# A change to a kernel

A Trainium2 kernel in raw Bass. Each change is traced through the code before it is run; then its result is given, and at the end why.

## The inputs

From the reference program:

~~~python
D_MODEL = 1024
BATCH = 1
SEQ = 256
DEPTH = 1
CHUNK = 64
N_LEFT_CHUNKS = 8
BAND = (N_LEFT_CHUNKS + 1) * CHUNK
ATT_HEADS = 8
HEAD_DIM = 64
ATT_WIDTH = ATT_HEADS * HEAD_DIM
MAX_REL = 128
SGU_BLOCK = 128
SGU_GROUPS = 8
SGU_WIDTH = 512
SGU_GROUP_DIM = SGU_WIDTH // SGU_GROUPS
IN_WIDTH = 3 * ATT_WIDTH + 2 * SGU_WIDTH
N_BRANCHES = 2
N_EXPERTS = 32
TOP_K = 4
D_EXPERT = D_MODEL
SWIGLU_LIMIT = 7.0
SWIGLU_ALPHA = 1.702
EXPERT_BLOCK = 256
N_MOD = 6
EPS = 1e-6
kernel_name = "hybrid_chunk_attn_gmlp_moe_block"
_drawn_inputs = setup_inputs
def setup_inputs(seed: int = 0) -> dict:
    key = jax.random.key(seed)
    ks = jax.random.split(key, 26)
    L, D = DEPTH, D_MODEL
    def nrm(k, shape, scale):
        return jax.random.normal(k, shape, jnp.float32) * scale
    return {
        "x": nrm(ks[0], (BATCH, SEQ, D), 1.0),
        "c": nrm(ks[1], (BATCH, D), 1.0),
        "w_ada": nrm(ks[2], (L, D, N_MOD * D), D ** -0.5),
        "b_ada": nrm(ks[3], (L, N_MOD * D), 0.02),
        "g_pre_mix": 1.0 + nrm(ks[4], (L, D), 0.05),
        "g_post_mix": 1.0 + nrm(ks[5], (L, D), 0.05),
        "w_in": nrm(ks[6], (L, D, IN_WIDTH), D ** -0.5),
        "rel_bias": nrm(ks[7], (L, ATT_HEADS, 2 * MAX_REL + 1), 0.5),
        "sgu_ln_g": 1.0 + nrm(ks[8], (L, SGU_WIDTH), 0.05),
        "sgu_ln_b": nrm(ks[9], (L, SGU_WIDTH), 0.02),
        "w_spatial": nrm(ks[10], (L, SGU_GROUPS, SGU_BLOCK, SGU_BLOCK), 0.5 * SGU_BLOCK ** -0.5),
        "b_spatial": 1.0 + nrm(ks[11], (L, SGU_GROUPS, SGU_BLOCK), 0.1),
        "w_branch_a": nrm(ks[12], (L, ATT_WIDTH, D), ATT_WIDTH ** -0.5),
        "w_branch_b": nrm(ks[13], (L, SGU_WIDTH, D), SGU_WIDTH ** -0.5),
        "w_gate": nrm(ks[14], (L, D, N_BRANCHES * D), D ** -0.5),
        "b_gate": nrm(ks[15], (L, N_BRANCHES * D), 0.02),
        "w_out": nrm(ks[16], (L, D, D), D ** -0.5),
        "g_pre_ffn": 1.0 + nrm(ks[17], (L, D), 0.05),
        "g_post_ffn": 1.0 + nrm(ks[18], (L, D), 0.05),
        "w_router": nrm(ks[19], (L, D, N_EXPERTS), D ** -0.5),
        "b_router": nrm(ks[20], (L, N_EXPERTS), 0.01),
        "w_gate_up": nrm(ks[21], (L, N_EXPERTS, D, 2 * D_EXPERT), D ** -0.5),
        "b_gate_up": nrm(ks[22], (L, N_EXPERTS, 2 * D_EXPERT), 0.02),
        "w_down": nrm(ks[23], (L, N_EXPERTS, D_EXPERT, D), D_EXPERT ** -0.5),
        "b_down": nrm(ks[24], (L, N_EXPERTS, D), 0.02),
    }
def setup_inputs(seed=0):
    import zlib
    import numpy as np
    out = dict(_drawn_inputs(seed))
    spreads = {}
    factors = {'b_gate': 4.127, 'b_gate_up': 6.096, 'b_down': 8.0, 'sgu_ln_g': 3.2, 'sgu_ln_b': 3.494}
    for name, (base, spread) in spreads.items():
        noise = np.random.default_rng([zlib.crc32(name.encode()), seed]).standard_normal(out[name].shape)
        drawn = base * np.exp(spread * noise) if base else spread * noise
        out[name] = __import__('jax').numpy.asarray(drawn.astype(out[name].dtype))
    for name, factor in factors.items():
        out[name] = (out[name] * factor).astype(out[name].dtype)
    return out
~~~

## The kernel

This version passes the check below. Parts that the changes do not touch are left out, as marked.

~~~python
from contextlib import ExitStack
import concourse.bass as bass
from concourse import mybir
ALU = mybir.AluOpType
ACT = mybir.ActivationFunctionType
F32 = mybir.dt.float32
I32 = mybir.dt.int32
BF16 = mybir.dt.bfloat16
AX = mybir.AxisListType
P = 128
TOK, D = 256, 1024
TT = TOK // P
KD = D // P
AW = 512
KA = AW // P
HEADS, HD = 8, 64
# ... lines 17 to 19 left out
NEXP, TOPK = 32, 4
F = 1024
TB = 64
NARROW = 32
NBLK = TOK // TB
BR = 256
NBR = F // BR
LIMIT, ALPHA, EPS = 7.0, 1.702, 1e-6
NEG = -1e30
TAKEN, FILLER = -3e38, 3e38
RANK, COUNT = 2 * NEXP, 4 * NEXP
BW = 3 * P
# ... lines 32 to 40 stand in the diff
IN_COL = {"q": 0, "k": AW, "v": 2 * AW, "u": 3 * AW, "vv": 4 * AW}
FIXED = 4
RUN = (NEXP - FIXED) // 4
RUN_RANK = (3 * RUN, 0, 2 * RUN, RUN)
def bias_rows_of(slot, hh):
    return slice(64 * slot + 32 * hh, 64 * slot + 32 * hh + NBR)
def page_of(name, part=0, half=0):
    return [n for n, pg in enumerate(PAGES) if pg[1:] == (name, part, half)][0]
def consumed(n):
    who, name, i, _ = PAGES[n]
    if who == "dve":
        return "dve_page", sum(1 for pg in PAGES[:n + 1] if pg[0] == "dve")
    if name in ("ba", "bb"):
# ... lines 54 to 60 stand in the diff
                  g_post_ffn, w_router, b_router, w_gate_up, b_gate_up, w_down, b_down, out):
    with ExitStack() as ctx:
        def sb(name, shape, dt=F32):
# ... lines 64 to 66 left out
        def sem(name):
            return ctx.enter_context(nc.semaphore(name))
# ... lines 69 to 75 left out
        vv = part(at5 + 2048, TT * AW).rearrange("p (t w) -> p t w", t=TT)
        ws = part(at5 + 3072, GROUPS * P).rearrange("p (g s) -> p g s", g=GROUPS)
        at6 = 6 * PAGE
        qT = part(at6, KA * TOK).rearrange("p (m t) -> p m t", m=KA)
        kT = part(at6 + 1024, KA * TOK).rearrange("p (m t) -> p m t", m=KA)
# ... lines 81 to 88 left out
        hT = part(at8 + 2048, KD * TOK).rearrange("p (k t) -> p k t", k=KD)
# ... lines 90 to 92 left out
        scale = part(at8 + 9216, D)
# ... lines 94 to 102 left out
        dhi_w = page(10).rearrange("p (k d) -> p k d", k=4)
# ... lines 104 to 106 left out
        acc = h_sb
        gain2 = sb("gain2", [P, D])
        ident = sb("ident", [P, P])
        ones = sb("ones", [P, P])
# ... lines 111 to 118 left out
        key_add, place_rank, key, key_T, larger, at_place, at_place_T = [grids[:, n, :] for n in range(7)]
# ... lines 120 to 127 left out
        before = work[:, 2432:2432 + P]
# ... lines 129 to 148 left out
        small = sb("small", [P, 352])
# ... lines 150 to 155 left out
        rms = small[:, 52:60]
        rstd = small[:, 60:68]
# ... lines 158 to 160 left out
        nmax = small[:, 88:92].rearrange("p (b s) -> p b s", b=2)
        psm = small[:, 92:96].rearrange("p (b s) -> p b s", b=2)
        prc = small[:, 96:100].rearrange("p (b s) -> p b s", b=2)
        eps_col = small[:, 100:101]
        b_rt = small[:, 104:136]
        mix_gain = small[:, 136:144]
# ... lines 167 to 172 stand in the diff
        r1 = small[:, 344:352]
        wr_shift_sum = small[:, 296:328]
        expert_rank = small[0:NEXP, 136:137]
        UP, TOKS, TURN = (0, 1), 2, 3
        pp = psum("pp", [P, 4, 512])
# ... lines 178 to 181 left out
        s_page = [sem(f"s_page{i}") for i in range(RING)]
        s_dve_page, s_split, s_qsplit = sem("s_dve_page"), sem("s_split"), sem("s_qsplit")
        s_x, s_c, s_ws, s_bm = sem("s_x"), sem("s_c"), sem("s_ws"), sem("s_bm")
        s_modrows, s_colrows, s_colT, s_cols = sem("s_modrows"), sem("s_colrows"), sem("s_colT"), sem("s_cols")
        s_ln, s_bs, s_wr = sem("s_ln"), sem("s_bs"), sem("s_wr")
        s_brow, s_bfill, s_brows, s_bias, s_bmask = (sem("s_brow"), sem("s_bfill"), sem("s_brows"),
# ... lines 188 to 193 stand in the diff
        s_wsm = sem("s_wsm")
        s_ssx, s_xr, s_xhat, s_xT = sem("s_ssx"), sem("s_xr"), sem("s_xhat"), sem("s_xT")
        s_mixcol, s_hTa, s_hTv = sem("s_mixcol"), sem("s_hTa"), sem("s_hTv")
        s_proj, s_projev = sem("s_proj"), sem("s_projev")
# ... lines 198 to 210 left out
        s_gates, s_bd, s_zero = sem("s_gates"), sem("s_bd"), sem("s_zero")
        s_dve, s_ordered = sem("s_dve"), sem("s_ordered")
        s_act = sem("s_act")
# ... lines 214 to 220 stand in the diff
        s_gfree = sem("s_gfree")
        s_gu, s_glu, s_lin, s_sig = sem("s_gu"), sem("s_glu"), sem("s_lin"), sem("s_sig")
        s_tmp, s_actv, s_aT, s_aTev = sem("s_tmp"), sem("s_actv"), sem("s_aT"), sem("s_aTev")
        s_y, s_ysb = sem("s_y"), sem("s_ysb")
# ... lines 225 to 233 left out
        dn_v = w_down[0].rearrange("e (g p r) n -> e p g (r n)", p=P, r=2)
# ... lines 235 to 248 left out
        def page_k(n, k):
            cols = D if PAGES[n][1] in ("ada", "wo", "ba", "bb") else AW
            return page(n % RING)[:, k * cols:(k + 1) * cols]
        def page_landed(eng, n):
            eng.wait_ge(s_page[n % RING], 16 * (n // RING + 1))
        def page_free(eng, n):
# ... lines 255 to 261 stand in the diff
        @block.sync
        def _(sp):
            def small_loads(n):
# ... lines 265 to 273 stand in the diff
                if n == 10:
                    sp.dma_start(ln_g, sgu_ln_g[0:1, :].to_broadcast([P, AW])).then_inc(s_ln, 16)
                    sp.dma_start(ln_b, sgu_ln_b[0:1, :].to_broadcast([P, AW])).then_inc(s_ln, 16)
                    for r in range(2):
                        sp.dma_start(bsb[HD * r:HD * r + HD, :, :],
                                     bs_v[r:r + 1].to_broadcast([HD, KA, P])).then_inc(s_bs, 16)
                if n == 14:
                    sp.dma_start(scale, g_pre_ffn[0:1, :].to_broadcast([P, D])).then_inc(s_gain[2], 16)
# ... lines 282 to 291 left out
            for n in range(len(PAGES)):
                small_loads(n)
                if n == page_of("gate", 3):
                    sp.wait_ge(s_sgu, KA // 2)
                    load_gu(1, 1, 1)
                if n == page_of("wo", 0):
                    sp.wait_ge(s_zero, 2)
                    for j in range(2):
                        sp.dma_start(y_sb[j * TB:j * TB + NEXP, :],
# ... lines 301 to 308 stand in the diff
                                 src[:, 2:4, :]).then_inc(s_page[n], 16)
                    continue
                if n == page_of("q"):
                    for half, signal in enumerate((s_qsplit, s_page[n])):
                        cols = slice(half * TOK, (half + 1) * TOK)
                        sp.dma_start(page(n).rearrange("p (k n) -> p k n", k=KD)[:, :, cols],
                                     src[:, :, cols]).then_inc(signal, 16)
                    continue
                sp.dma_start(page(n % RING).rearrange("p (k n) -> p k n", k=src.shape[1]),
                             src).then_inc(s_page[n % RING], 16)
# ... lines 319 to 326 stand in the diff
            load_gu(0, 0, 0)
            sp.wait_ge(s_pv, HEADS)
            load_gu(1, 1, 2)
            page_free(sp, page_of("ba"))
# ... lines 331 to 336 left out
            page_free(sp, page_of("wo", 1))
            load_gu(1, 1, 0)
            sp.wait_ge(s_spill, 16 * TT)
            sp.wait_ge(s_x1p, 2 * TT)
            sp.wait_ge(s_sqx, 2 * TT)
            sp.wait_ge(s_hm, 2 * TT)
# ... lines 343 to 349 stand in the diff
            def count_blocks(e):
                nb = sp.value_load(nblk_i[0:1, bass.ds(e, 1)], min_val=1, max_val=NBLK)
                sp.reg_add(done, done, nb)
                return sp.snap(done, min_val=1, max_val=NEXP * NBLK)
            total = count_blocks(0)
            dhi_expert = sp.alloc_register("sp_dhi_expert")
            sp.reg_mov(dhi_expert, 1)
            with sp.Fori(0, NEXP // 2 - 1) as i:
                for slot in range(2):
                    last_e = sp.snap(dhi_expert, min_val=0, max_val=NEXP - 1)
                    total = sp.snap(done, min_val=1, max_val=NEXP * NBLK)
                    sp.wait_ge(s_gfree, total * 3)
                    e = sp.value_load(expert_i[0:1, bass.ds(i * 2 + (2 + slot), 1)], min_val=0, max_val=NEXP - 1)
# ... lines 363 to 378 stand in the diff
                for half in range(2):
                    sp.wait_ge(s_yo, 2 * t + half + 1)
                    cols = slice(half * 512, half * 512 + 512)
# ... lines 382 to 384 left out
        def _(pool):
            g = nc.gpsimd
            g.memset(ident[:], 0.0).then_inc(s_pool, 1)
            g.memset(ones[:], 1.0).then_inc(s_pool, 1)
# ... lines 389 to 404 left out
            pool.wait_ge(s_bfill, 1)
            g.tensor_copy(brow_back[:, 0:BW - 1], brow[:, 0:BW - 1][:, ::-1]).then_inc(s_bfill, 1)
            g.memset(brow_back[:, BW - 1:BW], 0.0).then_inc(s_bfill, 1)
# ... lines 408 to 417 stand in the diff
            g.memset(bias[0:HD, :, 0:HD], NEG).then_inc(s_bmask, 1)
            for t in range(TT):
                pool.wait_ge(s_lnn, t + 1)
                pool.wait_ge(s_ln, 32)
                g.tensor_tensor(vv[:, t, :], vv[:, t, :], ln_g, ALU.mult).then_inc(s_lng, 1)
                pool.wait_ge(s_lng, t + 1)
                g.tensor_tensor(vv[:, t, :], vv[:, t, :], ln_b, ALU.add).then_inc(s_lnd, 1)
            pool.wait_ge(s_mod_v, 3)
            pool.dma_start(gain2_dram[:, :], gain2[0:1, :]).then_inc(s_gspill, 16)
            for m in range(KD):
                pool.wait_ge(s_mg, m + 1)
                g.tensor_tensor(mergedT[:, m, :], gates[:, m, :], gates[:, KD + m, :],
                                ALU.add).then_inc(s_merged, 1)
# ... lines 431 to 441 left out
            for e in range(FIXED):
                ins = g.memset(key_add[:, e:e + 1], 1e4 * (FIXED - e))
            ins.then_inc(s_places, 1)
            for t in range(TT):
                for half in range(2):
                    cols = slice(half * 512, half * 512 + 512)
                    pool.wait_ge(s_x1, 2 * t + half + 1)
                    g.tensor_tensor(h_sb[:, t, cols], x_sb[:, t, cols], scale[:, cols], ALU.mult).then_inc(s_hm, 1)
                for half in range(2):
                    cols = slice(half * 512, half * 512 + 512)
                    pool.wait_ge(s_hr, 2 * t + half + 1)
                    g.tensor_tensor(h_sb[:, t, cols], h_sb[:, t, cols], shift[:, cols], ALU.add).then_inc(s_h2, 1)
        @block.scalar
        def _(act):
# ... lines 456 to 470 left out
            a.activation(rms[:, 0:2], ssq[:, 0:2], ACT.Sqrt, scale=1.0 / D, bias=eps_col).then_inc(s_ssx, 1)
            act.wait_ge(s_xr, 1)
            for t in range(TT):
                a.activation(x_hat[:, t, :], x_sb[:, t, :], ACT.Copy, scale=rstd[:, t:t + 1]).then_inc(s_xhat, 1)
            bank = 0
            def evac(dst, func, n_banks=1, **kw):
                nonlocal bank
                act.wait_ge(s_proj, bank + 1)
                a.activation(dst, pp[:, bank % 4, :], func, **kw).then_inc(s_projev, 1)
                bank += 1
            def heads(buf, b):
# ... lines 482 to 495 stand in the diff
                nonlocal bank
# ... lines 497 to 502 stand in the diff
                evac(heads(ybT, b), ACT.Gelu)
            evac_col(shift_col)
            act.wait_ge(s_adasum, 4)
            a.copy(shift, po[:, 0:2, :].rearrange("p b n -> p (b n)")).then_inc(s_mod_a, 1)
            act.wait_ge(s_mv, TT)
            a.activation(rms[:, 2:4], meanvar[:, :, 1], ACT.Sqrt, bias=eps_col).then_inc(s_lnsq, 1)
# ... lines 509 to 515 left out
            for h in range(HEADS):
                if h == 6:
                    evac_col(scale_col)
                for i in range(2):
                    m = 2 * h + i
                    if i == 0:
                        act.wait_ge(s_proj, bank + 1)
                    ins = a.activation(gates[:, m, :], pp[:, bank % 4, i * TOK:(i + 1) * TOK], ACT.Sigmoid,
                                       bias=bg_col[:, m:m + 1])
                ins.then_inc(s_projev, 1)
# ... lines 526 to 531 left out
            for t in range(TT):
                for half in range(2):
                    act.wait_ge(s_wo, 1 if t == 0 else 2 + half)
                    a.activation(squares[half], po[:, 2 * t + half, :], ACT.Square,
                                 scale=float(D) ** -0.5,
# ... lines 537 to 541 left out
                for half in range(2):
                    act.wait_ge(s_x1, 2 * t + half + 1)
                    cols = slice(half * 512, half * 512 + 512)
                    a.activation(squares[half], x_sb[:, t, cols], ACT.Square,
                                 scale=float(D) ** -0.5,
# ... lines 547 to 553 left out
                for half in range(2):
                    act.wait_ge(s_hm, 2 * t + half + 1)
                    cols = slice(half * 512, half * 512 + 512)
                    a.activation(h_sb[:, t, cols], h_sb[:, t, cols], ACT.Copy,
                                 scale=rstd[:, 6 + t:7 + t]).then_inc(s_hr, 1)
# ... lines 559 to 572 left out
            with act.Fori(0, NEXP) as e:
                nb = act.value_load(nblk_i[0:1, bass.ds(e, 1)], min_val=1, max_val=NBLK)
                wide = act.value_load(wide_i[0:1, bass.ds(e, 1)], min_val=0, max_val=NBLK)
                def block_of(m, it, halves):
# ... lines 577 to 579 left out
                    for hh in range(2):
                        act.wait_ge(s_glu, halves[hh])
                        a.activation(sig[:, hh, 0:w // 2], glu[:, hh, 0:w // 2], ACT.Sigmoid,
                                     scale=ALPHA).then_inc(s_sig, 1)
# ... lines 584 to 589 left out
                    act.wait_ge(s_y, it)
# ... lines 591 to 621 left out
        def _(dve):
            v = nc.vector
            chain = 0
            def link(ins):
                nonlocal chain
                chain += 1
                ins.then_inc(s_dve, 1)
                dve.wait_ge(s_dve, chain)
# ... lines 630 to 632 left out
            v.tensor_tensor(c_act, c_col, c_sig, ALU.mult).then_inc(s_cact, 1)
            dve.wait_ge(s_cact, 2)
            def page_sum(n, half, ks):
# ... lines 636 to 644 stand in the diff
                        for h in range(2 if n >= 2 else 0):
                            rows, cols = slice(32 * h, 32 * h + NMOD), slice(512 * h, 512 * h + 512)
                            ins = v.scalar_tensor_tensor(out=acc[rows, n % 2, cols], in0=bm[h],
                                                         scalar=ident[rows, 32 * h + n:32 * h + n + 1],
                                                         in1=acc[rows, n % 2, cols], op0=ALU.mult, op1=ALU.add)
                        if n >= 2:
                            link(ins)
                        continue
                    ins = v.scalar_tensor_tensor(out=acc[:, n % 2, :], in0=page_k(pg, k), scalar=c_act[:, kk:kk + 1],
                                                 in1=acc[:, n % 2, :], op0=ALU.mult, op1=ALU.add)
                    if k < 3:
                        link(ins)
                    else:
                        ins.then_inc(s_dve_page, 1)
                        dve.wait_ge(s_dve_page, consumed(pg)[1])
            def modulation(n):
                dve.wait_ge(s_bm, 32)
                dve.wait_ge(s_adasum, n - 1)
                for half in range(2):
                    page_sum(n, half, range(4))
            def mod_bank(n):
# ... lines 666 to 684 stand in the diff
                    cols = slice(c_half * 512, c_half * 512 + 512)
                    ins = v.scalar_tensor_tensor(out=acc[:, 1, cols], in0=page_k(last, k)[:, cols],
                                                 scalar=c_act[:, 4 + k:5 + k], in1=acc[:, 1, cols],
                                                 op0=ALU.mult, op1=ALU.add)
                    if k < 3:
                        link(ins)
                    elif c_half == 0:
                        ins.then_inc(s_acc, 1)
                    else:
                        ins.then_inc(s_dve_page, 1)
            dve.wait_ge(s_cols, 1)
            for c_half in range(2):
# ... lines 697 to 715 stand in the diff
            dve.wait_ge(s_lnsq, 1)
            link(v.reciprocal(rstd[:, 2:4], rms[:, 2:4]))
            for t in range(TT):
                v.tensor_scalar(vv[:, t, :], vv[:, t, :], meanvar[:, t, 0:1], rstd[:, 2 + t:3 + t],
                                ALU.subtract, ALU.mult).then_inc(s_lnn, 1)
# ... lines 721 to 730 left out
            def normalise(h):
                dve.wait_ge(s_exp, h + 1)
                link(v.reciprocal(prc[:, h % 2, :], psm[:, h % 2, :]))
                v.tensor_scalar(prob[:, h % 2, 0:P], prob[:, h % 2, 0:P], prc[:, h % 2, 0:1], None, ALU.mult)
                v.tensor_scalar(prob[:, h % 2, P:BW], prob[:, h % 2, P:BW], prc[:, h % 2, 1:2], None,
                                ALU.mult).then_inc(s_prob, 1)
            def heads_out(m):
                dve.wait_ge(s_pv, 2 * m + 2)
# ... lines 739 to 745 stand in the diff
                dst = prob[:, 1, 0:TOK]
                link(v.tensor_tensor(dst.rearrange("p (b t) -> p b t", b=TT), src,
                                     bsb[:, m:m + 1, :].to_broadcast([P, TT, P]), ALU.add))
                v.tensor_tensor(ybT[:, m, :], ybT[:, m, :], dst, ALU.mult).then_inc(s_yb, 1)
                dve.wait_ge(s_yb, m + 1)
            for h in range(HEADS):
# ... lines 752 to 756 left out
                n, half = 4 + h // 4, h // 2 % 2
                if h % 4 == 0:
                    dve.wait_ge(s_adasum, n - 1)
# ... lines 760 to 766 stand in the diff
            link(v.tensor_tensor(wr_shift, wr, over_experts(shift_col), ALU.mult))
            v.tensor_reduce(wr_shift_sum, wr_shift.rearrange("p k e -> p e k"), AX.X, ALU.add)
            v.tensor_tensor(wr, wr, over_experts(scale_col), ALU.mult).then_inc(s_wr2, 1)
            dve.wait_ge(s_adasum, 5)
            dve.wait_ge(s_gain[2], 16)
            v.scalar_tensor_tensor(out=scale, in0=flat2(mod_bank(4)), scalar=1.0, in1=scale,
                                   op0=ALU.add, op1=ALU.mult).then_inc(s_mod_v, 1)
            dve.wait_ge(s_adasum, 6)
            dve.wait_ge(s_gain[3], 16)
            v.tensor_tensor(gain2[:], gain2[:], flat2(mod_bank(5)), ALU.mult).then_inc(s_mod_v, 1)
            v.memset(y_sb, 0.0).then_inc(s_zero, 1)
            v.memset(selgT, 0.0).then_inc(s_zero, 1)
            for m in range(KD):
                dve.wait_ge(s_br, m + 1)
                v.tensor_tensor(gates[:, m, :], branch_bank(m)[:, 0:TOK], gates[:, m, :], ALU.mult)
                v.tensor_tensor(gates[:, KD + m, :], branch_bank(m)[:, TOK:2 * TOK], gates[:, KD + m, :],
                                ALU.mult).then_inc(s_mg, 1)
            def weigh(t, half):
                cols = slice(half * 512, half * 512 + 512)
                dve.wait_ge(s_sqh, 2 * t + half + 1)
                v.tensor_tensor(h_sb[:, t, cols], po[:, 2 * t + half, :], gain1[:, cols], ALU.mult).then_inc(s_ug, 1)
            def first_part(t, which, first, signal):
                dve.wait_ge(signal, 2 * t + 1)
                v.tensor_scalar(part_ms[:, 2 * which + t:2 * which + t + 1], ssq[:, first + 2 * t:first + 1 + 2 * t], EPS,
                                None, ALU.add).then_inc(s_part, 1)
# ... lines 792 to 795 left out
            def residual(t):
                link(rstd_of(t, 0))
                dve.wait_ge(s_ug, 2 * t + 2)
                for half in range(2):
                    cols = slice(half * 512, half * 512 + 512)
                    v.scalar_tensor_tensor(out=x_sb[:, t, cols], in0=h_sb[:, t, cols], scalar=rstd[:, 4 + t:5 + t],
                                           in1=x_sb[:, t, cols], op0=ALU.mult, op1=ALU.add).then_inc(s_x1, 1)
# ... lines 803 to 810 left out
            def choose(t):
# ... lines 812 to 815 left out
                v.tensor_scalar(r1[:, t:t + 1], top8[:, t, 0:1], -1.0, None, ALU.mult).then_inc(s_ngm, 1)
# ... lines 817 to 839 left out
            for t in range(TT):
                ins = v.tensor_scalar(gate_tab[:, t, :], expo[:, t, :], r1[:, 6 + t:7 + t], None, ALU.mult)
            ins.then_inc(s_gates, 1)
# ... lines 843 to 849 left out
            for w in range(2):
                ins = v.tensor_reduce(nblk_f[:, w, :], over.rearrange("p e (m w) -> p e m w", w=2)[:, :, :, 1 - w],
# ... lines 852 to 860 left out
            v.tensor_scalar(rank[:], rank[:], -1.0, None, ALU.add).then_inc(s_tabs, 1)
# ... lines 862 to 865 left out
            def block_of(m, it, halves):
# ... lines 867 to 869 left out
                for hh in range(2):
# ... lines 871 to 877 left out
                    v.scalar_tensor_tensor(out=x_lin, in0=x_lin, scalar=1.0, in1=x_glu, op0=ALU.add,
                                           op1=ALU.mult).then_inc(s_tmp, 1)
                    dve.wait_ge(s_tmp, n)
                    dve.wait_ge(s_sig, n)
                    v.tensor_tensor(x_sig, x_lin, x_sig, ALU.mult).then_inc(s_actv, 1)
            def select(places, e):
                dve.wait_ge(s_tabs, 1)
                for t in range(TT):
                    ins = v.tensor_scalar(sel[:, t, :], places, rank[:, t, e], None, ALU.is_equal)
                ins.then_inc(s_sel, 1)
                for t in range(TT):
                    for c in range(2):
                        ins = v.tensor_scalar(selg[:, t, c, :], places, rank[:, t, e], gate_tab[:, t, e], ALU.is_equal,
                                              ALU.mult)
                ins.then_inc(s_selg, 1)
# ... lines 893 to 925 left out
            for t in range(TT):
                dve.wait_ge(s_fin, t + 1)
                v.tensor_tensor(y_out[:, t, 512:D], po[:, 2 * t + 1, :], gain2[:, 512:D], ALU.mult).then_inc(s_uf, 1)
                dve.wait_ge(s_sqf, 2 * t + 1)
                v.tensor_tensor(y_out[:, t, 0:512], po[:, 2 * t, :], gain2[:, 0:512], ALU.mult).then_inc(s_uf, 1)
            for t in range(TT):
# ... lines 932 to 934 left out
                for half in range(2):
                    cols = slice(half * 512, half * 512 + 512)
                    v.scalar_tensor_tensor(out=y_out[:, t, cols], in0=y_out[:, t, cols], scalar=rstd[:, t:t + 1],
                                           in1=x1_back[:, t, cols], op0=ALU.mult, op1=ALU.add).then_inc(s_yo, 1)
        @block.tensor
        def _(pe):
            t_ = nc.tensor
            pe.wait_ge(s_const, 1)
            pe.wait_ge(s_c, 16)
            t_.transpose(pp[:, 0, 0:KD], c_rows, ident[0:KD, 0:KD]).then_inc(s_cT, 1)
            pe.wait_ge(s_colrows, 64)
            t_.transpose(pp[:, 1, 0:4 * KD], col_rows, ident[0:4 * KD, 0:4 * KD]).then_inc(s_colT, 1)
            bank = 0
            def next_bank():
                nonlocal bank
                if bank >= 4:
                    pe.wait_ge(s_projev, bank - 3)
                bank += 1
                return pp[:, (bank - 1) % 4, :]
            def column_sums(n, c_half, stop=False):
                for j in range(4):
                    mm = t_.matmul(pp[:, 3 - c_half, 4 * n + j:4 * n + j + 1],
                                   acc[:, n % 2, (4 * c_half + j) * P:(4 * c_half + j + 1) * P], ones[:, 0:1], start=False,
                                   stop=stop and j == 3, skip_group_check=True)
                return mm
            pe.wait_ge(s_modrows, 16)
            for c_half in range(2):
                t_.matmul(pp[:, 3 - c_half, 0:8].rearrange("p (n j) -> p n j", n=2), mod_rows,
# ... lines 963 to 971 stand in the diff
                for _ in range(n):
                    t_.matmul(pp[:, 0, :], ident[:].bitcast(BF16)[:, 0:P], iota[:].bitcast(BF16), start=True, stop=True,
                              skip_group_check=True)
            spin(2)
            for t in range(TT):
                pe.wait_ge(s_xhat, t + 1)
                for k in range(KD):
                    mm = t_.transpose(xT_bank(k)[:, t * P:(t + 1) * P], x_hat[:, t, k * P:(k + 1) * P], ident[:])
# ... lines 980 to 988 stand in the diff
                for half in range(2):
                    mm = t_.matmul(po[:, 2 * (1 - n % 2) + half, :], ones[:], acc[:, n % 2, half * 512:(half + 1) * 512],
                                   start=True, stop=True)
                mm.then_inc(s_adasum, 1)
            def modulation_column(n):
                pe.wait_ge(s_dve_page, 2 * n + 2)
                ps = next_bank()
                for j in range(KD):
                    mm = t_.matmul(ps[:, j:j + 1], acc[:, n % 2, j * P:(j + 1) * P], ones[:, 0:1], start=True, stop=True)
                mm.then_inc(s_proj, 1)
            def page_T(name):
                pg = page_of(name)
                if name == "q":
                    pe.wait_ge(s_qsplit, 16)
                else:
                    page_landed(pe, pg)
                for b in range(2):
                    if name == "q" and b:
                        page_landed(pe, pg)
                    ps = next_bank()
# ... lines 1009 to 1018 stand in the diff
            def page_rows(name):
                pg = page_of(name)
                page_landed(pe, pg)
                for t in range(TT):
                    ps = next_bank()
                    for k in range(KD):
                        mm = t_.matmul(ps, hT[:, k, t * P:(t + 1) * P], page_k(pg, k), start=(k == 0),
# ... lines 1026 to 1039 stand in the diff
            modulation_column(3)
            modulation_sum(3)
            def spatial():
                pe.wait_ge(s_lnd, TT)
                pe.wait_ge(s_wsm, 1)
                pe.wait_ge(s_mod_v, 1)
                for m in range(KA):
                    for r in range(2):
                        for b in range(TT):
                            g = 2 * m + r
                            col = (m % 2) * TOK + b * P
                            mm = t_.matmul(po[HD * r:HD * r + HD, 2 + m // 2, col:col + P],
                                           vv[:, b, g * HD:(g + 1) * HD], wsT[:, g, :], start=True, stop=True)
                    if m % 2:
                        mm.then_inc(s_sgu, 1)
# ... lines 1055 to 1060 stand in the diff
                    pe.wait_ge(s_soft, h - 1)
                t_.matmul(po[:, h % 2, 0:P], qT[r:r + HD, m, 0:P], kT[r:r + HD, m, 0:P], start=True, stop=True)
                t_.matmul(po[:, h % 2, P:BW], qT[r:r + HD, m, P:TOK], kT[r:r + HD, m, :], start=True,
# ... lines 1064 to 1066 left out
            def gate_group(n):
                pg = page_of("gate", n // 2)
                if n % 2 == 0:
                    page_landed(pe, pg)
                ps = next_bank()
# ... lines 1072 to 1076 left out
                mm.then_inc(s_proj, 1)
            def branch(m, name, src):
                if m >= 4:
                    pe.wait_ge(s_mg, m - 3)
                else:
                    pe.wait_ge(s_projev, bank - 3 + m)
# ... lines 1083 to 1102 left out
            for h in range(HEADS):
# ... lines 1104 to 1113 left out
                if h == 0:
                    pe.wait_ge(s_yb, KA)
# ... lines 1116 to 1123 left out
            pe.wait_ge(s_ya, KA)
# ... lines 1125 to 1211 left out
            def block_of(m, it, halves, slot, landed, dhi_landed):
# ... lines 1213 to 1262 left out
                pe.wait_ge(s_selg, it)
                for t in range(TT):
                    mm = t_.transpose(pp[:, TOKS, t * P:(t + 1) * P], selg[:, t, :, :].rearrange("p c j -> p (c j)"),
# ... lines 1266 to 1276 stand in the diff
                    wd = dlo_w[slot][:, k, :] if k < 4 else dhi_w[:, k - 4, :]
                    at = (k % q) * P + (k // q) * m
# ... lines 1279 to 1284 stand in the diff
            first_half = pe.alloc_register("pe_first_half")
            pe.reg_mov(first_half, 1)
            with pe.Fori(0, NEXP // 2) as i:
                for slot in range(2):
                    nb = pe.value_load(nblk_i[0:1, bass.ds(i * 2 + slot, 1)], min_val=1, max_val=NBLK)
                    wide = pe.value_load(wide_i[0:1, bass.ds(i * 2 + slot, 1)], min_val=0, max_val=NBLK)
                    with pe.Fori(0, nb) as b:
# ... lines 1292 to 1294 left out
                        landed, dhi_landed = i * 16 + 16, i * 32 + 16 * (slot + 1)
# ... lines 1296 to 1327 left out
~~~

## The check

Each version is built for the chip and then run in the instruction-level simulator with its race detector on. The run must end, and the outputs must be finite and agree with the reference within bounds. A version can fail by a data race, a semaphore race, a deadlock, NaN or inf, wrong values, a read of memory that it has not written, or a refusal by the build. The simulator fills memory that was never written with NaN and refuses most reads of bytes that still belong to an earlier tile.

## Change 1, to the kernel above

~~~diff
--- before.py
+++ after.py
@@ -32,9 +32,9 @@
 PAGE = 4096
 PAIR = 2 * P
 RING = 5
-PAGES = [("dve", "ada", 0, 0), ("dve", "ada", 0, 1), ("dve", "ada", 1, 0), ("dve", "ada", 1, 1)]
-PAGES += [("pe", "q", 0, 0), ("pe", "k", 0, 0), ("dve", "ada", 2, 0), ("pe", "v", 0, 0), ("dve", "ada", 2, 1)]
-PAGES += [("pe", "vv", 0, 0), ("dve", "ada", 3, 0), ("pe", "u", 0, 0), ("dve", "ada", 3, 1)]
+PAGES = [("dve", "ada", 1, 0), ("dve", "ada", 1, 1), ("pe", "q", 0, 0), ("dve", "ada", 0, 0), ("dve", "ada", 0, 1)]
+PAGES += [("pe", "k", 0, 0), ("pe", "v", 0, 0), ("dve", "ada", 2, 0), ("pe", "vv", 0, 0), ("dve", "ada", 2, 1)]
+PAGES += [("pe", "u", 0, 0), ("dve", "ada", 3, 0), ("dve", "ada", 3, 1)]
 for _n in range(4):
     PAGES += [("pe", "gate", _n, 0), ("dve", "ada", 4 + _n // 2, _n % 2)]
 PAGES += [("pe", "ba", 0, 0), ("pe", "bb", 0, 0), ("pe", "wo", 0, 0), ("pe", "wo", 1, 0)]
@@ -54,7 +54,7 @@
         return "branch", KD
     if name == "wo":
         return "wo", TT + 1
-    turns = {"q": 0, "gate": 3 + i // 3}.get(name, 2)
+    turns = {"q": 0, "k": 0, "v": 2, "gate": 4 + i // 3}.get(name, 3)
     return "proj", 2 * sum(1 for pg in PAGES[:n + 1] if pg[0] == "pe") + turns
 def block_program(nc, x, c, w_ada, b_ada, g_pre_mix, g_post_mix, w_in, rel_rev, sgu_ln_g, sgu_ln_b,
                   w_spatial, b_spatial, w_branch_a, w_branch_b, w_gate, b_gate, w_out, g_pre_ffn,
@@ -167,6 +167,7 @@
         ffn_gain = small[:, 144:152]
         mix_scale = small[:, 152:160]
         mix_shift = small[:, 160:168]
+        q_col = small[:, 168:172]
         logit = small[:, 136:208].rearrange("p (t e) -> p t e", t=TT)
         top8 = small[:, 208:224].rearrange("p (t e) -> p t e", t=TT)
         untaken = small[:, 224:296].rearrange("p (t e) -> p t e", t=TT)
@@ -188,6 +189,7 @@
                                                      sem("s_bias"), sem("s_bmask"))
         s_gain = [sem(f"s_gain{i}") for i in range(4)]
         s_gspill, s_places, s_gback = sem("s_gspill"), sem("s_places"), sem("s_gback")
+        s_qfix, s_qT = sem("s_qfix"), sem("s_qT")
         s_const, s_pool, s_colsum, s_acc = sem("s_const"), sem("s_pool"), sem("s_colsum"), sem("s_acc")
         s_cT, s_csig, s_cact = sem("s_cT"), sem("s_csig"), sem("s_cact")
         s_adasum, s_mod_a, s_mod_v = sem("s_adasum"), sem("s_mod_a"), sem("s_mod_v")
@@ -214,7 +216,8 @@
         s_gup = [[sem(f"s_gup{b}{i}") for i in range(4)] for b in range(2)]
         s_bgu = [sem(f"s_bgu{b}") for b in range(2)]
         s_dlo = [sem(f"s_dlo{b}") for b in range(2)]
-        s_dhi = sem("s_dhi")
+        s_dhi = [sem(f"s_dhi{r}") for r in range(2)]
+        s_dhi_free = sem("s_dhi_free")
         s_nblk, s_selg = sem("s_nblk"), sem("s_selg")
         s_sel, s_hg, s_hgs, s_turn, s_turned = sem("s_sel"), sem("s_hg"), sem("s_hgs"), sem("s_turn"), sem("s_turned")
         s_selT, s_selTev = sem("s_selT"), sem("s_selTev")
@@ -255,7 +258,7 @@
             signal, count = consumed(n)
             eng.wait_ge({"dve_page": s_dve_page, "branch": s_br, "wo": s_wo, "proj": s_proj}[signal], count)
         def branch_bank(m):
-            return pp[:, (m + 2) % 4, :]
+            return pp[:, (m + 3) % 4, :]
         def xT_bank(k):
             return po[:, k // 2, (k % 2) * TOK:(k % 2 + 1) * TOK]
         block = ctx.enter_context(nc.Block())
@@ -265,9 +268,9 @@
                 if n == 0:
                     sp.dma_start(c_rows, c.rearrange("a (k p) -> (a k) p", p=P)).then_inc(s_c, 16)
                     sp.dma_start(brow[:, P - 1:BW], rel_rev[0]).then_inc(s_brow, 16)
-                if n == 3:
+                if n == 1:
                     sp.dma_start(x_sb, x_v).then_inc(s_x, 16)
-                if n == 6:
+                if n == 7:
                     sp.dma_start(ws, w_spatial[0].rearrange("g t s -> t g s")).then_inc(s_ws, 16)
                 if n == 8:
                     sp.dma_start(gain1, g_post_mix[0:1, :].to_broadcast([P, D])).then_inc(s_gain[1], 16)
@@ -301,8 +304,10 @@
                                      b_down[0][:, j * 512:(j + 1) * 512]).then_inc(s_bd, 16)
                 if n >= RING:
                     page_free(sp, n - RING)
+                if n - RING == page_of("q"):
+                    sp.wait_ge(s_qfix, 1)
                 src = page_src(n)
-                if n == 3:
+                if n == page_of("ada", 1, 1):
                     sp.dma_start(page(n)[:, 0:2 * D].rearrange("p (k n) -> p k n", k=2),
                                  src[:, 0:2, :]).then_inc(s_split, 16)
                     sp.dma_start(page(n)[:, 2 * D:4 * D].rearrange("p (k n) -> p k n", k=2),
@@ -319,8 +324,9 @@
             def load_dlo(slot, e):
                 sp.dma_start(dlo_w[slot].rearrange("p (g r) d -> p g (r d)", r=2),
                              dn_v[e, :, 0:2, :]).then_inc(s_dlo[slot], 16)
-            def load_dhi(e):
-                sp.dma_start(dhi_w.rearrange("p (g r) d -> p g (r d)", r=2), dn_v[e, :, 2:4, :]).then_inc(s_dhi, 16)
+            def load_dhi(e, r):
+                sp.dma_start(dhi_w[:, 2 * r:2 * r + 2, :].rearrange("p k d -> p (k d)"),
+                             dn_v[e, :, 2 + r, :]).then_inc(s_dhi[r], 16)
             load_bgu(0, 0)
             load_bgu(1, 1)
             page_free(sp, page_of("gate", 3))
@@ -343,7 +349,8 @@
             load_dlo(1, 1)
             sp.wait_ge(s_h2, 2 * TT)
             sp.wait_ge(s_lg, TT)
-            load_dhi(0)
+            for r in range(2):
+                load_dhi(0, r)
             sp.wait_ge(s_nblk, 1)
             done = sp.alloc_register("sp_blocks")
             sp.reg_mov(done, 0)
@@ -363,16 +370,22 @@
                     load_gu(slot, e, 0)
                     sp.wait_ge(s_gfree, total * 3 + 1)
                     load_gu(slot, e, 1)
+                    sp.wait_ge(s_dhi_free, total)
+                    load_dhi(last_e, 0)
                     sp.wait_ge(s_y, total)
-                    load_dhi(last_e)
+                    load_dhi(last_e, 1)
                     sp.reg_mov(dhi_expert, e)
                     load_bgu(slot, e)
                     for q in range(2, 4):
                         load_gu(slot, e, q)
                     load_dlo(slot, e)
                     count_blocks(i * 2 + (1 + slot))
-            sp.wait_ge(s_y, sp.snap(done, min_val=1, max_val=NEXP * NBLK))
-            load_dhi(sp.snap(dhi_expert, min_val=0, max_val=NEXP - 1))
+            total = sp.snap(done, min_val=1, max_val=NEXP * NBLK)
+            last_e = sp.snap(dhi_expert, min_val=0, max_val=NEXP - 1)
+            sp.wait_ge(s_dhi_free, total)
+            load_dhi(last_e, 0)
+            sp.wait_ge(s_y, total)
+            load_dhi(last_e, 1)
             sp.dma_start(x1_back, x1_dram[:, :, :]).then_inc(s_x1b, 16)
             sp.dma_start(gain2[:], gain2_dram[0:1, :].to_broadcast([P, D])).then_inc(s_gback, 16)
             for t in range(TT):
@@ -408,10 +421,10 @@
             pool.wait_ge(s_bfill, 3)
             pool.dma_start(bias_rows[:, :], brow_back).then_inc(s_brows, 16)
             pool.wait_ge(s_brows, 16)
-            pool.wait_ge(s_proj, 1)
+            pool.wait_ge(s_proj, 4)
             window = bass.AP(bias_rows, 0, [[1, P], [BW, HEADS], [1, TOK]])
             pool.dma_start(bias, window).then_inc(s_bias, 16)
-            pool.wait_ge(s_projev, 4)
+            pool.wait_ge(s_projev, 6)
             g.affine_select(out=wsT, in_=wsT, compare_op=ALU.is_ge, fill=0.0, base=0,
                             pattern=[[0, GROUPS], [1, P]], channel_multiplier=-1).then_inc(s_wsm, 1)
             pool.wait_ge(s_bias, 16)
@@ -482,14 +495,17 @@
                 return buf[:, 2 * b:2 * b + 2, :].rearrange("p m t -> p (m t)")
             for k in (0, 1, 2, 3, 6, 7):
                 act.wait_ge(s_mixcol, 1 if k < KD // 2 else 2)
+                a.activation(hT[:, k, :], xT_bank(k), ACT.Copy, scale=mix_scale[:, k:k + 1]).then_inc(s_hTa, 1)
+            for b in range(2):
+                evac(heads(qT, b), ACT.Copy, scale=float(HD) ** -0.5)
+            for k in (0, 1, 2, 3, 6, 7):
+                act.wait_ge(s_mixcol, 3 if k < KD // 2 else 4)
                 a.activation(hT[:, k, :], xT_bank(k), ACT.Identity, scale=mix_scale[:, k:k + 1],
                              bias=mix_shift[:, k:k + 1]).then_inc(s_hTa, 1)
             for b in range(2):
-                evac(heads(qT, b), ACT.Copy, scale=float(HD) ** -0.5)
+                evac(heads(kT, b), ACT.Copy)
             for b in range(2):
                 evac(wsT[:, 4 * b:4 * b + 4, :].rearrange("p g t -> p (g t)"), ACT.Copy)
-            for b in range(2):
-                evac(heads(kT, b), ACT.Copy)
             for t in range(TT):
                 evac(v_sb[:, t, :], ACT.Copy)
             def evac_col(col):
@@ -497,6 +513,9 @@
                 act.wait_ge(s_proj, bank + 1)
                 a.copy(col, pp[:, bank % 4, 0:KD]).then_inc(s_projev, 1)
                 bank += 1
+            act.wait_ge(s_proj, bank + 1)
+            a.activation(q_col, pp[:, bank % 4, 0:KA], ACT.Copy, scale=float(HD) ** -0.5).then_inc(s_projev, 1)
+            bank += 1
             for t in range(TT):
                 evac(vv[:, t, :], ACT.Gelu)
             for b in range(2):
@@ -636,9 +655,7 @@
                 pg = page_of("ada", n, half)
                 for k in ks:
                     kk = 4 * half + k
-                    if pg == 3 and k == 0:
-                        dve.wait_ge(s_split, 16)
-                    elif k == ks[0] or (pg == 3 and k == 2):
+                    if k == ks[0]:
                         page_landed(dve, pg)
                     if kk == 0:
                         link(v.tensor_scalar(acc[:, n % 2, :], page_k(pg, k), c_act[:, kk:kk + 1], None, ALU.mult))
@@ -666,19 +683,18 @@
                 return po[:, 2:4, :] if n % 2 == 0 else po[:, 0:2, :]
             def flat2(ap):
                 return ap.rearrange("p b n -> p (b n)")
-            page_sum(0, 0, range(4))
-            page_sum(0, 1, range(4))
+            page_sum(1, 0, range(4))
             dve.wait_ge(s_colT, 1)
             v.tensor_copy(bg_col, pp[:, 1, 0:2 * KD])
             v.tensor_copy(mix_gain, pp[:, 1, 2 * KD:3 * KD])
             v.tensor_copy(ffn_gain, pp[:, 1, 3 * KD:4 * KD]).then_inc(s_cols, 1)
-            page_sum(1, 0, range(4))
-            dve.wait_ge(s_ssx, 1)
-            v.reciprocal(rstd[:, 0:2], rms[:, 0:2]).then_inc(s_xr, 1)
             last = page_of("ada", 1, 1)
             for k in range(4):
                 if k == 0:
                     dve.wait_ge(s_split, 16)
+                if k == 1:
+                    dve.wait_ge(s_ssx, 1)
+                    v.reciprocal(rstd[:, 0:2], rms[:, 0:2]).then_inc(s_xr, 1)
                 if k == 2:
                     page_landed(dve, last)
                 for c_half in range(2):
@@ -697,19 +713,41 @@
                 ks = slice(4 * c_half, 4 * c_half + 4)
                 dve.wait_ge(s_colsum, c_half + 1)
                 v.scalar_tensor_tensor(out=mix_scale[:, ks], in0=pp[:, 3 - c_half, 4:8], scalar=1.0,
-                                       in1=mix_gain[:, ks], op0=ALU.add, op1=ALU.mult)
-                v.tensor_copy(mix_shift[:, ks], pp[:, 3 - c_half, 0:4]).then_inc(s_mixcol, 1)
+                                       in1=mix_gain[:, ks], op0=ALU.add, op1=ALU.mult).then_inc(s_mixcol, 1)
             dve.wait_ge(s_mixcol, 2)
             dve.wait_ge(s_xT, 1)
             for k in (4, 5):
+                v.tensor_scalar(hT[:, k, :], xT_bank(k), mix_scale[:, k:k + 1], None, ALU.mult).then_inc(s_hTv, 1)
+            page_sum(0, 0, range(4))
+            page_sum(0, 1, range(4))
+            for c_half in range(2):
+                ks = slice(4 * c_half, 4 * c_half + 4)
+                dve.wait_ge(s_adasum, c_half + 1)
+                v.tensor_copy(mix_shift[:, ks], pp[:, 3 - c_half, 0:4]).then_inc(s_mixcol, 1)
+            dve.wait_ge(s_mixcol, 4)
+            for k in (4, 5):
                 v.tensor_scalar(hT[:, k, :], xT_bank(k), mix_scale[:, k:k + 1], mix_shift[:, k:k + 1],
                                 ALU.mult, ALU.add).then_inc(s_hTv, 1)
+            for k in range(KD):
+                w_q = page_k(page_of("q"), k)
+                if k == 0:
+                    ins = v.tensor_scalar(acc[:, 1, 0:AW], w_q, mix_shift[:, k:k + 1], None, ALU.mult)
+                else:
+                    ins = v.scalar_tensor_tensor(out=acc[:, 1, 0:AW], in0=w_q, scalar=mix_shift[:, k:k + 1],
+                                                 in1=acc[:, 1, 0:AW], op0=ALU.mult, op1=ALU.add)
+                if k < KD - 1:
+                    link(ins)
+            ins.then_inc(s_qfix, 1)
             modulation(2)
             dve.wait_ge(s_adasum, 3)
             dve.wait_ge(s_gain[1], 16)
             v.tensor_tensor(gain1, gain1, flat2(mod_bank(2)), ALU.mult).then_inc(s_mod_v, 1)
+            dve.wait_ge(s_projev, 9)
             modulation(3)
-            dve.wait_ge(s_projev, 10)
+            for m in range(KA):
+                ins = v.tensor_scalar(qT[:, m, :], qT[:, m, :], q_col[:, m:m + 1], None, ALU.add)
+            ins.then_inc(s_qT, 1)
+            dve.wait_ge(s_projev, 11)
             for t in range(TT):
                 link(v.bn_stats(stats[:, t, :], vv[:, t, :]))
                 v.bn_aggr(meanvar[:, t, :], stats[:, t, :]).then_inc(s_mv, 1)
@@ -739,7 +777,7 @@
                 v.tensor_copy(yaT[:, m, :], po[:, 3, 0:TOK]).then_inc(s_ya, 1)
             scores_bias(0)
             dve.wait_ge(s_bs, 32)
-            dve.wait_ge(s_projev, 12)
+            dve.wait_ge(s_projev, 13)
             for m in range(KA):
                 dve.wait_ge(s_sgu, m // 2 + 1)
                 src = po[:, 2 + m // 2, (m % 2) * TOK:(m % 2 + 1) * TOK].rearrange("p (b t) -> p b t", b=TT)
@@ -760,7 +798,7 @@
                 page_sum(n, half, range(2 * (h % 2), 2 * (h % 2) + 2))
             heads_out(KA - 1)
             dve.wait_ge(s_wr, 32)
-            dve.wait_ge(s_projev, 20)
+            dve.wait_ge(s_projev, 21)
             link(v.scalar_tensor_tensor(out=scale_col, in0=scale_col, scalar=1.0, in1=ffn_gain, op0=ALU.add, op1=ALU.mult))
             def over_experts(col):
                 return col.rearrange("p (k a) -> p k a", a=1).to_broadcast([P, KD, NEXP])
@@ -963,9 +1001,6 @@
                           ident[0:2 * KD, 0:2 * KD].rearrange("p (n j) -> p n j", n=2)[:, :, 4 * c_half:4 * c_half + 4],
                           start=True, stop=False, skip_group_check=True)
             pe.wait_ge(s_pool, 2)
-            pe.wait_ge(s_dve_page, 2)
-            column_sums(0, 0).then_inc(s_adasum, 1)
-            column_sums(0, 1).then_inc(s_adasum, 1)
             pe.wait_ge(s_cact, 1)
             pe.wait_ge(s_const, 3)
             def spin(n):
@@ -980,9 +1015,9 @@
             mm.then_inc(s_xT, 1)
             spin(6)
             pe.wait_ge(s_acc, 1)
-            column_sums(1, 0, stop=True).then_inc(s_colsum, 1)
-            pe.wait_ge(s_dve_page, 4)
-            column_sums(1, 1, stop=True).then_inc(s_colsum, 1)
+            column_sums(1, 0).then_inc(s_colsum, 1)
+            pe.wait_ge(s_dve_page, 2)
+            column_sums(1, 1).then_inc(s_colsum, 1)
             pe.wait_ge(s_cols, 1)
             def modulation_sum(n):
                 pe.wait_ge(s_dve_page, 2 * n + 2)
@@ -1009,10 +1044,12 @@
                     for i in range(2):
                         m = 2 * b + i
                         for k in range(KD):
-                            if name == "q" and m == 0:
-                                signal, count = {4: (s_hTv, 1), 5: (s_hTv, 2), 6: (s_hTa, 5), 7: (s_hTa, 6)}.get(
-                                    k, (s_hTa, k + 1))
-                                pe.wait_ge(signal, count)
+                            if name in ("q", "k") and m == 0:
+                                later = name == "k"
+                                if k in (4, 5):
+                                    pe.wait_ge(s_hTv, 2 * later + k - 3)
+                                else:
+                                    pe.wait_ge(s_hTa, 6 * later + (k + 1 if k < 4 else k - 1))
                             mm = t_.matmul(ps[:, i * TOK:(i + 1) * TOK], page_k(pg, k)[:, m * P:(m + 1) * P],
                                            hT[:, k, :], start=(k == 0), stop=(k == KD - 1))
                     mm.then_inc(s_proj, 1)
@@ -1026,14 +1063,22 @@
                                        stop=(k == KD - 1))
                     mm.then_inc(s_proj, 1)
             page_T("q")
+            pe.wait_ge(s_dve_page, 4)
+            for c_half in range(2):
+                column_sums(0, c_half, stop=True).then_inc(s_adasum, 1)
+            page_T("k")
             pe.wait_ge(s_ws, 16)
             for b in range(2):
                 ps = next_bank()
                 for i in range(4):
                     mm = t_.transpose(ps[:, i * P:(i + 1) * P], ws[:, 4 * b + i, :], ident[:])
                 mm.then_inc(s_proj, 1)
-            page_T("k")
             page_rows("v")
+            pe.wait_ge(s_qfix, 1)
+            ps = next_bank()
+            for m in range(KA):
+                mm = t_.matmul(ps[:, m:m + 1], acc[:, 1, m * P:(m + 1) * P], ones[:, 0:1], start=True, stop=True)
+            mm.then_inc(s_proj, 1)
             modulation_sum(2)
             page_rows("vv")
             page_T("u")
@@ -1055,6 +1100,7 @@
             def scores(h):
                 m, r = h // 2, HD * (h % 2)
                 if h == 0:
+                    pe.wait_ge(s_qT, 1)
                     pe.wait_ge(s_projev, 6)
                     pe.wait_ge(s_mod_a, 1)
                 if h >= 2:
@@ -1266,11 +1312,11 @@
                                       ident[:])
                 mm.then_inc(s_selT, 1)
                 pe.wait_ge(s_dlo[slot], landed)
-                order = sorted(range(KD), key=lambda k: (k % q >= q // 2, k))
+                order = sorted(range(KD), key=lambda k: (k >= 4, k >= 6, k % q >= q // 2, k))
                 for n, k in enumerate(order):
-                    if k == 4:
-                        pe.wait_ge(s_dhi, dhi_landed)
-                    if n == KD // 2:
+                    if k in (4, 6):
+                        pe.wait_ge(s_dhi[k // 2 - 2], dhi_landed)
+                    if n == 2:
                         pe.wait_ge(s_aTev, halves[1])
                     if n == KD - 1:
                         pe.wait_ge(s_selTev, it)
@@ -1279,6 +1325,8 @@
                     for j in range(tiles):
                         mm = t_.matmul(pp[j * m:(j + 1) * m, UP[0], 0:w], actT[:, at:at + m],
                                        wd[:, j * w:(j + 1) * w], start=(n == 0), stop=(n == KD - 1))
+                    if n == 5:
+                        mm.then_inc(s_dhi_free, 1)
                 mm.then_inc(s_y, 1)
             item = pe.alloc_register("pe_item")
             pe.reg_mov(item, 0)
~~~

### Trace

1. The hunks, in order.
   - PAGES is reordered: 0,1 = ada1; 2 = q; 3,4 = ada0; 5 = k; 6 = v; 7 = ada2,0; 8 = vv; 9 = ada2,1; 10 = u; 11,12 = ada3; gates follow.
   - `turns` in `consumed` changes.
   - `q_col = small[:, 168:172]` is new.
   - `s_qfix` and `s_qT` are new; `s_dhi` becomes a pair; `s_dhi_free` is new.
   - `branch_bank` moves from m+2 to m+3.
   - SP: x loads at n 1, ws at n 7, `s_qfix` guards the reuse of q's slot, the split page is found by name, and `load_dhi` goes in two parts.
   - Pool: waits `s_proj` 4 and `s_projev` 6.
   - ACT: hT is written twice (scale only, then scale and shift), k is evacuated before wsT, and `q_col` is evacuated.
   - DVE: modulation 1 comes first, then mix_scale, hT, modulation 0, mix_shift, hT again, the q correction in `acc[:, 1, 0:AW]`, and the add to qT. Its `s_projev` counts are raised.
   - PE: `column_sums(0, ...)` runs after page q, k precedes the ws transposes, one bank is added for q_col, and there are waits on hT, `s_qT` and the dhi pair.

2. Page signals. Page 1 sends its first half to `s_split` and its second to `s_page[1]`, and the `last` loop waits for both. Page 6 takes `s_page[1]` to 32, and `page_landed` asks 16*(6//5+1) = 32. Page 2 (q) uses `s_qsplit` and `s_page[2]` = 16. The DVE pages count ada1 = 1,2; ada0 = 3,4; ada2 = 5,6; ada3 = 7,8, and `2 * n + 2` for n = 2 and 3 gives 6 and 8. These agree.

3. Projection counts. PE produces q 1,2; k 3,4; ws 5,6; v 7,8; q_col 9; vv 10,11; u 12,13; the shift column 14; gates 15 onward, with the scale column before group 6. `consumed` gives q 2, k 4, v 6+2 = 8, vv 8+3 = 11, u 10+3 = 13, gate0 12+4 = 16, gate2 16+4 = 20, gate3 18+5 = 23. The DVE waits 11, 13 and 21 match vv, u and the scale column. The total of 23 banks leaves bank index 23 % 4 = 3, which agrees with `branch_bank` m+3. Thus q sits in pp banks 0,1 and k in banks 2,3.

4. Could SP and PE deadlock over `s_qfix`? Page 7 needs slot 2 and therefore `s_qfix`. The correction needs page q, pages 3 and 4, and `s_adasum` 2, which PE gives after q. None needs page 7. ws is issued before that wait, at n 7, behind `page_free` of page 1 only. No cycle appears here.

5. Is acc reused safely? The q correction writes `acc[:, 1]` after DVE waited for `s_colsum` 2, so the sums of modulation 1 are read by then. `modulation(3)` overwrites `acc[:, 1]` after `dve.wait_ge(s_projev, 9)`, which follows the q_col matmuls. `modulation(2)` writes `acc[:, 0]` after `s_adasum` 2. That closes it.

6. hT is overwritten in place. ACT writes the second values after evacuating both q banks (`s_proj` 2), so q's matmuls have read hT. DVE writes k 4,5 after `s_adasum` 2, whose matmuls follow q on PE; MATMULs complete in program order. PE's k-page waits are `s_hTa` 7..12 and `s_hTv` 3,4, which match the second round. The operands hold.

7. PSUM banks 2 and 3 are now shared more tightly. `column_sums` writes `pp[:, 3 - c_half, 4*n+j]`, so c_half 1 of the shift sits in bank 2. DVE reads it by `v.tensor_copy(mix_shift[:, ks], pp[:, 3 - c_half, 0:4]).then_inc(s_mixcol, 1)`: c_half 0 reads bank 3 and makes `s_mixcol` 3; c_half 1 reads bank 2 and makes it 4. Page k then takes `next_bank()` with bank 2, below 4, so no `s_projev` wait; the bank returned is `pp[:, 2, :]`. What keeps its first matmul behind the bank 2 copy?

8. PE's instructions in that window:
   - `column_sums(0, 0)` gives `s_adasum` 1 and `column_sums(0, 1)` gives 2.
   - `page_landed(pe, 5)` concerns DMA.
   - For k = 0, m = 0 the wait is `s_hTa` 6+1 = 7, and the matmul with start=True then writes `pp[:, 2, 0:256]`.

   ACT's seventh increment sits behind `act.wait_ge(s_mixcol, 3 if k < KD // 2 else 4)`, which is 3 for k = 0. The value 3 proves only the bank 3 copy. k = 1, 2, 3 likewise need only 3. The first wait implying `s_mixcol` 4 is k = 4 (`s_hTv` 3), after four matmuls into bank 2.

9. Could a different wait close it? ACT's q evacuations depend on `s_proj` 1,2, before the shift sums. `s_adasum` is PE's own signal and orders DVE behind PE, not PE behind DVE. The DVE copy of c_half 1 starts after `s_adasum` 2 and nothing reports its completion to PE before that matmul. So DVE's read of `pp[:, 2, 0:4]` and PE's write of `pp[:, 2, 0:256]` are unordered, over the same bytes. The PSUM page of the Trainium skill says bank and quadrant accesses by two engines must be semaphore-guarded. In time the copy is short and the ACT pass sits between, so values may well come out right, but no chain of signals orders the pair.

10. The bank 3 case: k's b = 1 group writes bank 3 after b = 0, behind `s_hTv` 3, so it is ordered. The mix_scale reads of columns 4:8 precede `page_sum(0, ...)`, and PE waits `s_dve_page` 4 before the shift sums, so they are ordered too. Those reads fall mid-group in the bank; the PSUM page allows a synchronised read of a partial sum.

11. q_col: PE sums W^T·shift, ACT scales it by HD**-0.5, and DVE adds it per partition to qT after `s_projev` 9; `s_qT` guards the scores. The columns 168:172 lie inside `logit`, which belongs to the much later router. The algebra is right.

12. The dhi pair: `dhi_w[:, 2r:2r+2]` is 2·D wide, like `dn_v[e, :, 2 + r, :]`. The order puts 4,5 at n = 4,5 and 6,7 last; `s_dhi_free` at n == 5 follows both uses of half 0. Each semaphore receives 16 per expert, matching `i * 32 + 16 * (slot + 1)`. The `halves[1]` wait at n == 2 comes before any second-half k for q of 2, 4 or 8; the line that sets q is left out.

13. Weighing: counts, slots, algebra and the down-projection split hold. One fault remains: page k's first matmuls write PSUM bank 2 while only `s_mixcol` 3 is proven, against the DVE read that ends with `s_mixcol` 4. It is independent of data, and a race detector that follows semaphores should meet it early. The forecast is a data race on `pp` bank 2.

Verdict before the run: it fails with a data race (chance of passing: 14 in 100).

### Result

The version failed with a data race.

~~~text
PsumBankConflict: PSUM bank conflict (core 0): DVE READ(pp) and the earlier PE WRITE(pp) both use PSUM bank 2, partitions 0-31, and nothing orders them: the earlier instruction is PE instruction #77 and engine DVE is only synchronized with PE instructions through #76.
Prior Instruction I-1620 :  PE Matmult wait:S[s_hTa]>=7 out=[dt.float32@pp_set+1024:[[2048, 128], [1, 256]]] in=[dt.float32@arena_set+34816:[[45056, 128], [1, 256]], dt.float32@arena_set:[[45056, 128], [1, 128]]] start_tensor_calc=True stop_tensor_calc=False tile_size=(128, 128) tile_position=(0, 0) 
Current Instruction I-842 : DVE TensorCopy wait:S[s_adasum]>=2 out=[dt.float32@small_set+164:[[352, 128], [1, 4]]] in=[dt.float32@pp_set+1024:[[2048, 128], [1, 4]]]  update:S[s_mixcol]++1
~~~

## Trying a fix

Steps 7 to 9 found this fault. PE #77, behind `s_hTa` 7, writes `pp` bank 2 while DVE I-842, the second `mix_shift` copy, reads it. A repair can put PE behind `s_mixcol` 4; before `page_T("k")` it covers every bank 2 write of k.

~~~diff
--- before.py
+++ after.py
@@ -1067,4 +1067,5 @@
             for c_half in range(2):
                 column_sums(0, c_half, stop=True).then_inc(s_adasum, 1)
+            pe.wait_ge(s_mixcol, 4)
             page_T("k")
             pe.wait_ge(s_ws, 16)
~~~

The fourth `s_mixcol` increment is on the bank 2 copy, so k's first matmul now follows it. DVE reaches that copy with `s_adasum` 2, which PE gives before the new wait, and pages 3 and 4 need no slot freed, so no cycle arises. No count changes. The remaining risk is a second fault in the left-out memory overlays or in the later dhi loop, whose printed counts and waits agree. Chance of passing: 82 in 100.

The patched version passed the check.

The run confirms that the new wait closes the race and that no other fault hid behind it in the simulator; the patched version was not run on a chip. It cures the fault by ordering the conflicting accesses. What is given up is the overlap of k's first four matmuls with the second shift copy. The bank 3 copy was already ordered, so the printed code shows no other pair to order.

## Why change 1 failed

The deciding rule is in the Trainium skill's PSUM page: two engines on one bank and quadrant need a semaphore between them, and a chip raises `PSUM_COLLISION` on overlap. Before the change, both shift copies preceded `s_mixcol` 2. Page q's k = 4 matmul waited for `s_hTv` 1, which follows that value, and only then did the ws transposes take banks 2 and 3.

The trace in hindsight. The forecast was right, by the right cause; steps 7 to 9 decided it.

Step 4 is false in one word: ws is said to be "behind `page_free` of page 1 only". SP also passes `page_free` of page 0 before page 5. That gate, `s_dve_page` 1, is implied by 2, so the conclusion stands.

Step 12 leaned on the left-out line that sets q, and its order holds for 2, 4 and 8. Step 9's remark that values "may well come out right" is a guess, and the message, which names the PE write as the earlier access, gives it no support. The patched version's pass supports the counts, the dhi split and the q correction together in the simulator; none was tested alone.

To carry over. When a matmul is moved ahead among shared PSUM banks, check that a chain of waits puts its first write to each bank and quadrant behind every earlier access there by another engine; a wait on the earlier copy of a two-part result does not cover the second.
